# A change to a kernel

A Trainium2 kernel in Tile. Each change is traced through the code before it is run; then its result is given, and at the end why.

## The inputs

From the reference program:

~~~python
D_MODEL = 1024
BATCH = 1
SEQ = 256
DEPTH = 2
N_META = 16
BLOCK = 128
MLA_HEADS = 4
Q_LORA = 256
KV_LORA = 256
QK_NOPE = 128
QK_ROPE = 64
QK_HEAD = QK_NOPE + QK_ROPE
V_HEAD = 128
MLA_WIDTH = MLA_HEADS * V_HEAD
RET_HEADS = 4
RET_HEAD = 128
RET_WIDTH = RET_HEADS * RET_HEAD
MIX_WIDTH = MLA_WIDTH + RET_WIDTH
IN_SIZES = (Q_LORA, KV_LORA, QK_ROPE, RET_WIDTH, RET_WIDTH, RET_WIDTH, RET_WIDTH)
N_IN = sum(IN_SIZES)
D_FF = -(-(8 * D_MODEL) // (3 * 256)) * 256
ROPE_BASE = 10000.0
EPS = 1e-6
NEG_INF = -1e30
GRID_W = 64
CTX_LEN = 256
N_MIXERS = 3
N_POOL_LAYERS = len(range(0, DEPTH, N_MIXERS))
N_DIFF_LAYERS = len(range(1, DEPTH, N_MIXERS))
N_NAT_LAYERS = len(range(2, DEPTH, N_MIXERS))
D_FF_2 = ((8 * D_MODEL // 3 + 255) // 256) * 256
N_MOD = 9
POOL_WINDOWS = (2, 4, 8, 16)
POOL_GROUPS = len(POOL_WINDOWS)
POOL_GW = D_MODEL // POOL_GROUPS
DIFF_HEADS = 8
DIFF_HD = D_MODEL // DIFF_HEADS // 2
NAT_HEADS = 16
NAT_HD = D_MODEL // NAT_HEADS
def setup_inputs(seed=0):
    out = dict(first_inputs(seed))
    for name, value in second_inputs(seed + 1).items():
        if name != "x":
            out[name + "_2"] = value
    return out
def setup_inputs(seed=0):
    import zlib
    import numpy as np
    out = dict(_drawn_inputs(seed))
    spreads = {}
    factors = {'q_a_norm_g': 4.433,
     'q_norm_g': 4.878,
     'k_norm_g': 4.316,
     'mla_out_norm_g': 3.22,
     'ret_norm_g': 5.916,
     'ret_norm_b': 5.604,
     'ffn_norm_g': 3.307,
     'ada_b_2': 6.915,
     'pool_scale_2': 23.113,
     'diff_lam_2': 6.103,
     'diff_subln_g_2': 200.0,
     'ctx_2': 3.047,
     'norm_g_2': 4.728,
     'ffn_w_in_2': 2.729,
     'ffn_w_out_2': 2.731}
    for name, (base, spread) in spreads.items():
        noise = np.random.default_rng([zlib.crc32(name.encode()), seed]).standard_normal(out[name].shape)
        drawn = base * np.exp(spread * noise) if base else spread * noise
        out[name] = __import__('jax').numpy.asarray(drawn.astype(out[name].dtype))
    for name, factor in factors.items():
        out[name] = (out[name] * factor).astype(out[name].dtype)
    return out
~~~

## The kernel

This version passes the check below. Parts that the changes do not touch are left out, as marked.

~~~python
import math
import numpy as np
import concourse.bass as bass
import concourse.bacc as bacc
import concourse.tile as tile
from concourse import mybir
from concourse.bass_utils import run_bass_kernel_spmd
F32 = mybir.dt.float32
F32R = mybir.dt.float32r
AF = mybir.ActivationFunctionType
ALU = mybir.AluOpType
AX = mybir.AxisListType.X
PSUM = bass.MemoryType.PSUM
P = 128
D = 1024
KT = D // P
META = 16
SEQ = 256
L1 = META + SEQ
NTOK = META + SEQ + 256
FF = 2816
FT = FF // P
THIRDS = ((0, 8), (8, 16), (16, 22))
EPS = 1e-6
NEG = -1e30
LAM_INIT = 0.8 - 0.6 * math.exp(-0.3 * 1)
ZT = dict(ckv=0, cq=2, kpe=4, rk=5, rq=9, rv=13, rg=17)
NZ = 21
GAINS = [
# ... lines 30 to 32 left out
GOFF = {}
# ... lines 34 to 37 left out
NG = _o
def build(tc, nc, a):
    with (
        tc.tile_pool(name="const", bufs=1) as cp,
        tc.tile_pool(name="wraw", bufs=4) as wraw,
        tc.tile_pool(name="whi", bufs=4) as whi,
        tc.tile_pool(name="wlo", bufs=4) as wlo,
        tc.tile_pool(name="adaw", bufs=3) as adaw,
        tc.tile_pool(name="small", bufs=2) as small,
        tc.tile_pool(name="pd", bufs=3, space=PSUM) as pd,
        tc.tile_pool(name="pa", bufs=3, space=PSUM) as pa,
        tc.tile_pool(name="pst", bufs=1, space=PSUM) as pstat,
        tc.tile_pool(name="pada", bufs=1, space=PSUM) as pada,
    ):
        def const(name, shape):
            t = cp.tile(list(shape), F32, name=name)
            nc.scalar.dma_start(t, a[name])
            return t
        R = cp.tile([P, KT, NTOK], F32, name="R")
        for k in range(KT):
            nc.sync.dma_start(R[:, k, 0:L1], a["tok"][:, k, 0:L1])
        G = const("gains", [P, NG])
        ones = cp.tile([P, P], F32, name="ones")
        nc.vector.memset(ones, 1.0)
        eps = cp.tile([P, 1], F32, name="eps")
        nc.vector.memset(eps, EPS)
        sel = cp.tile([P, 4, P], F32, name="sel")
# ... lines 65 to 67 left out
        half = cp.tile([P, 32], F32, name="half")
        nc.gpsimd.memset(half, 0.0)
        nc.gpsimd.memset(half[0:64, :], 1.0)
        ident = cp.tile([P, P], F32, name="ident")
        cmat = cp.tile([P, P], F32, name="cmat")
        csil = cp.tile([P, KT, 32], F32, name="cpad")
        lamt = cp.tile([P, 4, 64], F32, name="lam")
        eps192 = cp.tile([P, 1], F32, name="eps192")
        nc.vector.memset(eps192, 192.0 * EPS)
        warm = cp.tile([P, 1], F32, name="warm")
        def sqrt_table(src):
            nc.scalar.activation(warm, src, AF.Sqrt, scale=0.0, bias=eps)
        sqrt_table(eps)
        mod = [cp.tile([P, 72, 2], F32, name=f"mod{i}") for i in range(2)]
        def g(name, i, rows=slice(0, P)):
            c = GOFF[name] + i
            return G[rows, c:c + 1]
        def psd():
            return pd.tile([P, 512], F32, name="psd")
        def psa():
            return pa.tile([P, 512], F32, name="psa")
        def wload(src, cols=1024, eng=None):
            r = wraw.tile([P, 1024], F32, name="wr")
            nc.sync.dma_start(r[:, :cols], src)
            h = whi.tile([P, 1024], F32R, name="wh")
            lo = wlo.tile([P, 1024], F32R, name="wl")
            split(r[:, :cols], h[:, :cols], lo[:, :cols], eng)
            return h, lo
        def wtile(w, i):
            return w[0][:, i * P:(i + 1) * P], w[1][:, i * P:(i + 1) * P]
        def mm3(ps, terms):
            n = len(terms)
            for i, ((ah, al), (bh, bl)) in enumerate(terms):
                nc.tensor.matmul(ps, ah, bh, start=(i == 0), stop=False)
                nc.tensor.matmul(ps, ah, bl, start=False, stop=False)
                nc.tensor.matmul(ps, al, bh, start=False, stop=(i == n - 1))
        def split(src, h, lo, eng=None):
            nc.scalar.copy(h, src)
            (eng or nc.vector).tensor_tensor(out=lo, in0=src, in1=h, op=ALU.subtract)
        def stt(out, in0, scalar, in1, op0, op1):
            nc.vector.scalar_tensor_tensor(out=out, in0=in0, scalar=scalar, in1=in1, op0=op0, op1=op1)
        def tt(out, in0, in1, op):
            nc.vector.tensor_tensor(out=out, in0=in0, in1=in1, op=op)
        def act(out, in_, func, **kw):
            nc.scalar.activation(out, in_, func, **kw)
        def rstd_of(pool, src, n, scale, bias=None):
            sd = pool.tile([P, L1], F32, name="sd")
            act(sd[:, :n], src, AF.Sqrt, scale=scale, bias=eps if bias is None else bias)
            rs = pool.tile([P, L1], F32, name="rs")
            nc.vector.reciprocal(rs[:, :n], sd[:, :n])
            return rs
        def norm_rstd(pool, c0, c1, eng=None):
            eng = eng or nc.gpsimd
            n = c1 - c0
            w = n // 4
            acc = pool.tile([P, L1], F32, name="acc")
            terms = [acc]
            for k in range(KT):
                sq = acc if k == 0 else pool.tile([P, L1], F32, name="sq")
                act(sq[:, :n], R[:, k, c0:c1], AF.Square)
                if k == KT - 1:
                    terms.append(sq)
                elif k > 0:
                    eng.tensor_tensor(out=acc[:, :n], in0=acc[:, :n], in1=sq[:, :n], op=ALU.add)
            ps = psa()
            for i, t in enumerate(terms):
                for q in range(4):
                    nc.tensor.matmul(ps[32 * q:32 * q + 32, :w], ones[:, :32], t[:, q * w:(q + 1) * w],
                                     start=(i == 0), stop=(i == 1))
            rs = rstd_of(pool, ps[:, :w], w, 1.0 / D)
            ps = psa()
            for q in range(4):
                nc.tensor.matmul(ps[:, q * w:(q + 1) * w], sel[:, q, :], rs[:, :w], start=True, stop=True)
            return ps
        def adab(i):
            return G[:, GOFF["adab"] + i * 72:GOFF["adab"] + (i + 1) * 72]
        def ada_units():
            for s in range(6):
                ps = pada.tile([P, 512], F32, name="psada")
                for k in range(KT):
                    for qh in range(2):
                        w = adaw.tile([P, 2, 384], F32, name="aw")
                        nc.sync.dma_start(w, a["ada_w0"][s, k, qh])
                        for qi in range(2):
                            q = qh * 2 + qi
                            nc.tensor.matmul(ps[32 * q:32 * q + 32, :384], csil[:, k, :], w[:, qi, :],
                                             start=(k == 0), stop=(k == KT - 1))
                    if k < KT - 1:
                        yield
                ev = small.tile([P, 512], F32, name="aev")
                nc.scalar.copy(ev[:, :384], ps[:, :384])
                pt = pada.tile([P, 512], F32, name="psada")
                for t in range(3):
                    nc.tensor.transpose(pt[:, t * P:(t + 1) * P], ev[:, t * P:(t + 1) * P], ident)
                for t in range(3):
                    j = s * 3 + t
                    bias = adab(0).rearrange("p (q j) -> p q j", q=4)[:, :, j:j + 1]
                    tt(mod[0].rearrange("p (q j) v -> p q j v", q=4)[:, :, j, :],
                       pt[:, t * P:(t + 1) * P].rearrange("p (q r) -> p q r", q=4)[:, :, 0:2],
                       bias.to_broadcast([P, 4, 2]), ALU.add)
                yield
        def ada_units_v(pool):
            for s in range(9):
                acc = pool.tile([P, 2, 1024], F32, name="vacc")
                for k in range(KT):
                    w = pool.tile([P, 1024], F32, name="vw", bufs=2)
                    nc.sync.dma_start(w, a["ada_w1"][s, k])
                    for v in range(2):
                        c = csil[:, k, v:v + 1]
                        if k == 0:
                            nc.vector.tensor_scalar(out=acc[:, v, :], in0=w, scalar1=c, scalar2=None, op0=ALU.mult)
                        else:
                            stt(acc[:, v, :], w, c, acc[:, v, :], ALU.mult, ALU.add)
                    if k < KT - 1:
                        yield
                ps = pada.tile([P, 512], F32, name="psada")
                for q in range(4):
                    nc.tensor.matmul(ps[32 * q:32 * q + 32, :], ones[:, :32],
                                     acc[:, q // 2, q % 2 * 512:q % 2 * 512 + 512], start=True, stop=True)
                ev = small.tile([P, 512], F32, name="aev")
                nc.scalar.copy(ev, ps)
                pt = pada.tile([P, 512], F32, name="psada")
                for t in range(4):
                    nc.tensor.transpose(pt[:, t * P:(t + 1) * P], ev[:, t * P:(t + 1) * P], ident)
                pv = pt.rearrange("p (t v h r) -> p t v h r", t=4, v=2, h=2)
                for v in range(2):
                    for h in range(2):
                        j = s * 8 + h * 4
                        tt(mod[1][:, j:j + 4, v], pv[:, :, v, h, 0], adab(1)[:, j:j + 4], ALU.add)
                yield
        units = {}
        left = [48, 72]
        def ada(i, n):
            n = min(n, left[i])
            if n > 0:
                with tc.high_priority(offset=0 if i else -200):
                    for _ in range(n):
                        next(units[i])
                left[i] -= n
        units[0] = ada_units()
        def rope_half(out, ps, cos, sin, c0, c1, pool):
            t1 = pool.tile([P, L1], F32, name="rt1")
            t2 = pool.tile([P, L1], F32, name="rt2")
            s = slice(c0, c1)
            n = c1 - c0
            tt(t1[:, s], ps[:, :n], cos[:, s], ALU.mult)
            tt(t2[0:64, s], ps[64:128, :n], sin[64:128, s], ALU.mult)
            tt(t2[64:128, s], ps[0:64, :n], sin[0:64, s], ALU.mult)
            nc.gpsimd.tensor_tensor(out=out, in0=t1[:, s], in1=t2[:, s], op=ALU.add)
        def head_stat(ps, h, n, terms):
            for i, (lhs, sq) in enumerate(terms):
                nc.tensor.matmul(ps[32 * h:32 * h + 32, :n], lhs, sq, start=(i == 0), stop=(i == len(terms) - 1))
        def bcast(rs, h, n):
            ps = psa()
            nc.tensor.matmul(ps[:, :n], sel[:, h, :], rs[:, :n], start=True, stop=True)
            return ps
        def block1_mix(l, tab, H, tables):
# ... lines 225 to 227 left out
            with (
                tc.tile_pool(name=f"mix{l}", bufs=1) as mp,
                tc.tile_pool(name=f"mt{l}", bufs=2) as mt,
            ):
                rs = norm_rstd(small, 0, L1, nc.vector if l == 0 else None)
                for k in range(KT):
                    t = mt.tile([P, L1], F32, name="ht")
                    stt(t, R[:, k, 0:L1], g("attn", l * 8 + k), rs[:, :L1], ALU.mult, ALU.mult)
                    split(t, Hh[:, k, :], Hl[:, k, :])
                def z(t, c0, c1):
                    w = wload(a["w_in"][l, t])
                    ps = psd()
                    mm3(ps[:, :c1 - c0], [(wtile(w, k), (Hh[:, k, c0:c1], Hl[:, k, c0:c1])) for k in range(KT)])
                    return ps
                def lora(t0, c0, gname):
                    n = L1 - c0
                    raw = mp.tile([P, 2, L1], F32, name="raw")
                    hi = mp.tile([P, 2, L1], F32R, name=f"hi_{gname}")
                    lo = mp.tile([P, 2, L1], F32R, name=f"lo_{gname}")
                    pst = pstat.tile([P, 512], F32, name="psst")
                    for i in range(2):
                        ps = z(t0 + i, c0, L1)
                        sq = mt.tile([P, L1], F32, name="ht")
# ... lines 251 to 254 left out
                    for i in range(2):
                        t = mt.tile([P, L1], F32, name="ht")
# ... lines 257 to 264 left out
                sqkp = mp.tile([P, L1], F32, name="sqkp")
                act(sqkp, ps[:, :L1], AF.Square)
                kr = mp.tile([64, L1], F32, name="kr")
                t1 = mt.tile([P, L1], F32, name="rt1")
                t2 = mt.tile([P, L1], F32, name="rt2")
# ... lines 270 to 273 left out
                gqk = mp.tile([P, 1], F32, name="gqk")
                tt(gqk, g("qn", l), g("kn", l), ALU.mult)
                wk = wload(a["w_kv_b"][l, 0])
                kn = [mp.tile([P, L1], F32, name=f"kn{h}") for h in range(4)]
                kp = [mp.tile([P, L1], F32, name=f"kp{h}") for h in range(2)]
                qn = [mp.tile([P, L1], F32, name=f"qn{h}") for h in range(4)]
                qp = [mp.tile([P, L1], F32, name=f"qp{h}") for h in range(4)]
                for h in range(4):
                    nc.gpsimd.memset(qp[h][hi_ if h % 2 == 0 else lo_, :], 0.0)
                pst = pstat.tile([P, 512], F32, name="psst")
                for h in range(4):
                    ps = psd()
                    mm3(ps[:, :L1], [(wtile(wk, h * 2 + k), (ckv[0][:, k, :], ckv[1][:, k, :])) for k in range(2)])
                    sq = mt.tile([P, L1], F32, name="sqh")
# ... lines 288 to 296 left out
                pst = pstat.tile([P, 512], F32, name="psst")
                for h in range(4):
# ... lines 299 to 304 left out
                    sq = mt.tile([P, L1], F32, name="sqh")
# ... lines 306 to 309 left out
                    sq2 = mt.tile([P, L1], F32, name="sqp")
                    act(sq2[:, :nq], ps[:, :nq], AF.Square)
                    t1 = mt.tile([P, L1], F32, name="rt1")
                    t2 = mt.tile([P, L1], F32, name="rt2")
# ... lines 314 to 318 left out
                sd = small.tile([P, L1], F32, name="sd")
# ... lines 320 to 323 left out
                rqt = mp.tile([P, 2, 4], F32, name="rqt")
                if l == 0:
                    nc.tensor.transpose(ps[0:META, 256:384], sd[:, 0:META], ident)
                    rqm = mp.tile([META, 4, 1], F32, name="rqm")
# ... lines 328 to 331 left out
                V = mp.tile([P, 3, 512], F32, name="V")
# ... lines 333 to 342 left out
                Yh = mp.tile([P, 4, L1], F32R, name="Yh")
                Yl = mp.tile([P, 4, L1], F32R, name="Yl")
                Y = ((Yh, Yl), (Hh, Hl))
                PT0 = [mp.tile([P, L1], F32, name=f"pt0_{h}") for h in range(4)]
                for h in range(4):
                    nc.gpsimd.memset(PT0[h], 0.0)
                if l == 0:
# ... lines 350 to 355 left out
                    sm = mp.tile(sh, F32, name="sm_m")
                    mx = mp.tile([META, 4, 1], F32, name="mx_m")
                    sl = mp.tile([META, 4, 1], F32, name="sl_m")
# ... lines 359 to 372 left out
                def out_t(pst, h, v0, v1, v2, p0, p12):
                    ps = psa()
                    nc.tensor.matmul(ps[:, 0:nq], v0, p0, start=True, stop=False)
                    nc.tensor.matmul(ps[:, META - c0:nq], v1, p12[:, 0:256], start=False, stop=False)
                    nc.tensor.matmul(ps[:, 144 - c0:nq], v2, p12[:, 256:384], start=False, stop=True)
                    o = mp.tile([P, L1], F32, name=f"oh{h}")
                    sq = mt.tile([P, L1], F32, name="sqh")
                    act(sq[:, :nq], ps[:, :nq], AF.Square)
                    nc.scalar.copy(o[:, :nq], ps[:, :nq])
                    head_stat(pst, h, nq, [(ones[:, :32], sq[:, :nq])])
                    return o
                os = []
                pst = pstat.tile([P, 512], F32, name="psst")
                for h in range(4):
# ... lines 387 to 390 left out
                    sm = mt.tile([P, 416], F32, name="sm")
                    nm = mt.tile([P, 2], F32, name="nm")
                    sl = mt.tile([P, 2], F32, name="sl")
# ... lines 394 to 398 left out
                    rl = mt.tile([P, 2], F32, name="rl")
# ... lines 400 to 410 left out
                    pt = mt.tile([P, 384], F32, name="pt")
# ... lines 412 to 416 left out
                for h in range(4):
                    ps = bcast(rs, h, nq)
                    t = mt.tile([P, L1], F32, name="ht")
                    stt(t[:, :nq], os[h][:, :nq], g("mlao", l * 4 + h), ps[:, :nq], ALU.mult, ALU.mult)
                    split(t[:, :nq], Yh[:, h, c0:], Yl[:, h, c0:])
                rkt = [mp.tile([P, L1], F32, name=f"rk{h}") for h in range(4)]
                rqq = [mp.tile([P, L1], F32, name=f"rq{h}") for h in range(4)]
                rgs = mp.tile([P, 4, L1], F32, name="rgs")
                Vr = [mp.tile([P, 384], F32, name=f"vr{h}") for h in range(4)]
                for hh in range(4):
                    for t in (5 + hh, 9 + hh, 13 + hh, 17 + hh):
# ... lines 428 to 435 left out
                        elif kind == 2:
                            ps = z(t, 0, L1)
                            f = mt.tile([P, L1], F32, name="ht")
                            nc.scalar.copy(f, ps[:, :L1])
                            pv = psa()
                            nc.tensor.matmul(pv[:, 0:128], f[:, 16:144], cmat, start=True, stop=True)
                            nc.tensor.matmul(pv[:, 128:256], f[:, 144:272], cmat, start=True, stop=True)
                            nc.tensor.matmul(pv[0:META, 256:384], f[:, 0:META], cmat, start=True, stop=True)
                            nc.gpsimd.memset(Vr[h][:, 256:384], 0.0)
                            nc.scalar.copy(Vr[h][:, 0:256], pv[:, 0:256])
                            nc.vector.tensor_copy(Vr[h][0:META, 256:384], pv[0:META, 256:384])
                        else:
                            ps = z(t, c0, L1)
                            act(rgs[:, h, c0:], ps[:, :nq], AF.Silu)
                if l == 0:
                    act(csil, csil, AF.Silu)
                ada(0, 4)
                def wout(half_):
                    yh, yl = Y[half_]
                    for mg in range(4):
                        w = wload(a["w_out"][l, half_, mg])
                        for mi in range(2):
                            m = mg * 2 + mi
                            ps = psd()
                            mm3(ps[:, :nq], [(wtile(w, mi * 4 + k), (yh[:, k, c0:], yl[:, k, c0:]))
                                             for k in range(4)])
                            tt(R[:, m, c0:L1], ps[:, :nq], R[:, m, c0:L1], ALU.add)
                        ada(0, 1)
                os = []
                pst = pstat.tile([P, 512], F32, name="psst")
                for h in range(4):
# ... lines 467 to 471 left out
                    st = mt.tile([P, 384], F32, name="pt")
                    tt(st[:, 0:256], ps[:, 0:256], dec[:, h, 0:256], ALU.mult)
                    tt(st[:, 256:384], ps[:, 256:384], dec[:, h, 0:128], ALU.mult)
                    tt(PT0[h][0:META, c0:], ps0[0:META, c0:L1], dec[0:META, h, c0:], ALU.mult)
                    os.append(out_t(pst, h, Vr[h][:, 256:384], Vr[h][:, 0:128], Vr[h][:, 128:256], PT0[h][:, c0:], st))
                rs = rstd_of(small, pst[:, :nq], nq, 1.0 / 128)
                for h in range(4):
                    ps = bcast(rs, h, nq)
                    t = mt.tile([P, L1], F32, name="ht")
                    stt(t[:, :nq], os[h][:, :nq], g("retg", l * 4 + h), ps[:, :nq], ALU.mult, ALU.mult)
                    t2 = mt.tile([P, L1], F32, name="rt2")
# ... lines 483 to 486 left out
        def gate_up(ws, hs, H, ht, c0, c1):
            n = c1 - c0
            pg, pu = psd(), psd()
            for ps, w in ((pg, ws[0]), (pu, ws[1])):
                mm3(ps[:, :n], [(wtile(w, k), (H[0][:, k, c0:c1], H[1][:, k, c0:c1])) for k in range(KT)])
            sg = ht.tile([P, 512], F32, name="sg")
            act(sg[:, :n], pg[:, :n], AF.Silu)
            hf = ht.tile([P, 512], F32, name="hf")
            tt(hf[:, :n], sg[:, :n], pu[:, :n], ALU.mult)
            split(hf[:, :n], hs[0][:, c0:c1], hs[1][:, c0:c1])
            return sg
        def block1_ffn(l, H):
            c0 = 0 if l == 0 else META
            with (
                tc.tile_pool(name=f"hid{l}", bufs=1) as hp,
                tc.tile_pool(name=f"ht{l}", bufs=2) as ht,
            ):
                rs = norm_rstd(small, c0, L1)
                n = L1 - c0
                for k in range(KT):
                    t = ht.tile([P, L1], F32, name="hn")
                    stt(t[:, c0:], R[:, k, c0:L1], g("ffn", l * 8 + k), rs[:, :n], ALU.mult, ALU.mult)
                    split(t[:, c0:], H[0][:, k, c0:], H[1][:, k, c0:])
                for j0, j1 in THIRDS:
                    hs = []
                    for j in range(j0, j1):
                        w = [wload(a["w_gate_up"][l, j, i]) for i in range(2)]
                        hs.append((hp.tile([P, L1], F32R, name=f"hh{j - j0}"), hp.tile([P, L1], F32R, name=f"hl{j - j0}")))
# ... lines 515 to 517 left out
                        if j % 3 != 2:
                            ada(0, 1)
                    for m in range(KT):
                        w = wload(a["w_down"][l, m, :, j0 * P:j1 * P], (j1 - j0) * P)
                        ps = psd()
                        mm3(ps[:, :n], [(wtile(w, jj), (hs[jj][0][:, c0:], hs[jj][1][:, c0:])) for jj in range(j1 - j0)])
                        tt(R[:, m, c0:L1], ps[:, :n], R[:, m, c0:L1], ALU.add)
        with tc.tile_pool(name="b1", bufs=1) as bp:
            tab = []
            for nm, sh in (("ropem", [P, L1]), ("cosr", [P, L1]), ("sinr", [P, L1]), ("dec", [P, 4, L1]),
                           ("mask", [P, L1])):
                tab.append(bp.tile(sh, F32, name=nm))
            def tables():
                for t, nm in zip(tab[:1] + [ident] + tab[1:] + [cmat, csil, lamt],
                                 ("ropem", "ident", "cosr", "sinr", "dec", "mask", "cmat", "cpad", "lam")):
                    nc.sync.dma_start(t, a[nm])
            H = (bp.tile([P, KT, L1], F32R, name="Hh"), bp.tile([P, KT, L1], F32R, name="Hl"))
            for l in range(2):
                block1_mix(l, tab, H, tables)
                if l == 0:
                    for k in range(KT):
                        nc.sync.dma_start(R[:, k, L1:], a["tok"][:, k, L1:])
                block1_ffn(l, H)
        off = (META, L1)
        def sect(i, s):
            return mod[i][:, s * 8:(s + 1) * 8, :]
        def block2(bp):
            ada(0, 48)
            Hh = bp.tile([P, KT, 512], F32R, name="H2h")
            Hl = bp.tile([P, KT, 512], F32R, name="H2l")
            H = (Hh, Hl)
            As = {}
            def scales(i, n):
                s = n * 3
                A = bp.tile([P, KT, 2], F32, name=f"A{i}{s}")
                gn = G[:, GOFF["n2"] + (i * 3 + n) * 8:GOFF["n2"] + (i * 3 + n + 1) * 8]
                for v in range(2):
                    stt(A[:, :, v], sect(i, s + 1)[:, :, v], 1.0, gn, ALU.add, ALU.mult)
                As[i, n] = A
            def norm2(i, n, v):
                s = n * 3
                A = As[i, n]
                o = off[v]
                rs = norm_rstd(small, o, o + 256)
                for k in range(KT):
                    t = nt_pool.tile([P, 256], F32, name="nt")
                    sh = mod[i][:, s * 8 + k, v:v + 1]
                    c = slice(v * 256, (v + 1) * 256)
                    stt(t, R[:, k, o:o + 256], A[:, k, v:v + 1], rs[:, :256], ALU.mult, ALU.mult)
                    if k % 2:
                        t2 = nt_pool.tile([P, 256], F32, name="nt2", bufs=2)
                        act(t2, t, AF.Identity, bias=sh)
                        split(t2, Hh[:, k, c], Hl[:, k, c], nc.gpsimd)
                    else:
                        act(Hh[:, k, c], t, AF.Identity, bias=sh)
                        stt(Hl[:, k, c], t, sh, Hh[:, k, c].bitcast(F32), ALU.add, ALU.subtract)
            def ffn(i, f, streams, nxt):
                n = f * 2
                hg = bp.tile([P, KT, 2], F32, name=f"hg{i}{f}")
                nc.vector.tensor_scalar(out=hg, in0=sect(i, n * 3 + 2), scalar1=0.5, scalar2=None, op0=ALU.mult)
                with (
                    tc.tile_pool(name=f"hid2{i}{f}", bufs=1) as hp,
                    tc.tile_pool(name=f"ht2{i}{f}", bufs=2) as ht,
                ):
                    nt = 256 * len(streams)
                    both = len(streams) == 2
                    for j0, j1 in THIRDS:
                        hs = []
                        def down(w, m, vs):
                            c0, c1 = vs[0] * 256, vs[-1] * 256 + 256
                            ps = psd()
                            mm3(ps[:, :c1 - c0], [(wtile(w, jj), (hs[jj][0][:, c0:c1], hs[jj][1][:, c0:c1]))
                                                  for jj in range(j1 - j0)])
                            for v in vs:
                                o = v * 256 - c0
                                r = R[:, m, off[v]:off[v] + 256]
                                stt(r, ps[:, o:o + 256], hg[:, m, v:v + 1], r, ALU.mult, ALU.add)
                        for j in range(j0, j1):
                            w = [wload(a["ffn_w_in"][i, f, j, q]) for q in range(2)]
                            hs.append((hp.tile([P, 512], F32R, name=f"hh{j - j0}"),
                                       hp.tile([P, 512], F32R, name=f"hl{j - j0}")))
                            if j == 0:
                                w0 = w
                            if j < 2 and both:
                                if j == 1:
                                    for v in range(2):
                                        for q, wq in enumerate((w0, w)):
                                            gate_up(wq, hs[q], H, ht, v * 256, v * 256 + 256)
                            else:
                                sg = gate_up(w, hs[-1], H, ht, 0, nt)
                                if j == FT - 1:
                                    sqrt_table(sg[:, 0:1])
                                if i == 0 and j < 16:
                                    ada(1, 3)
                        if i == 0 and f == 1 and j1 == FT:
                            ada(1, 72)
                            for q in range(3):
                                scales(1, q)
                        ws = []
                        for m in range(KT):
                            w = wload(a["ffn_w_out"][i, f, m, :, j0 * P:j1 * P], (j1 - j0) * P)
                            if j1 == FT and m >= 5 and both:
                                ws.append(w)
                                if m == KT - 1:
                                    for v in range(2):
                                        for q in range(3):
                                            down(ws[q], 5 + q, (v,))
                                        nxt(v)
                            else:
                                down(w, m, streams)
                    if not both:
                        nxt(0)
            def pool_mix(pp, nxt):
                pg = pp.tile([P, KT, 2], F32, name="pg")
# ... lines 632 to 634 left out
                def project(v):
                    if not w:
                        w.extend(wload(a["pool_w"][q]) for q in range(2))
                    for b in range(2):
                        uh = pp.tile([P, 1024], F32R, name=f"uh{b}")
                        ul = pp.tile([P, 1024], F32R, name=f"ul{b}")
                        for gp in range(2):
                            ps = psd()
                            for gi in range(2):
                                q = gp * 2 + gi
                                ts_ = slice(v * 256 + b * P, v * 256 + b * P + P)
                                mm3(ps[:, gi * 256:(gi + 1) * 256],
                                    [((Hh[:, q * 2 + k, ts_], Hl[:, q * 2 + k, ts_]),
                                      (w[gp][0][:, (gi * 2 + k) * 256:(gi * 2 + k + 1) * 256],
                                       w[gp][1][:, (gi * 2 + k) * 256:(gi * 2 + k + 1) * 256])) for k in range(2)])
                            c = slice(gp * 512, gp * 512 + 512)
                            split(ps, uh[:, c], ul[:, c])
                        U[v, b] = (uh, ul)
                def mix(v):
                    if not mw:
                        mw.extend(wload(a["pool_m"][q], 1024, nc.gpsimd) for q in range(2))
                    for m in range(KT):
                        q = m // 2
                        ps = psd()
                        c = slice(m * P, (m + 1) * P)
                        mm3(ps[:, :256], [((U[v, b][0][:, c], U[v, b][1][:, c]),
                                           (mw[q // 2][0][:, (q % 2 * 2 + b) * 256:(q % 2 * 2 + b + 1) * 256],
                                            mw[q // 2][1][:, (q % 2 * 2 + b) * 256:(q % 2 * 2 + b + 1) * 256]))
                                          for b in range(2)])
                        r = R[:, m, off[v]:off[v] + 256]
                        stt(r, ps[:, :256], pg[:, m, v:v + 1], r, ALU.mult, ALU.add)
                    nxt(v)
                return project, mix
            def diff_mix(nxt):
                with (
                    tc.tile_pool(name="dm", bufs=1) as dp,
                    tc.tile_pool(name="dt", bufs=2) as dt,
                ):
                    cos2 = dp.tile([P, SEQ], F32, name="cos2")
                    nc.scalar.dma_start(cos2, a["cos2"])
                    sin2 = dp.tile([P, SEQ], F32, name="sin2")
                    nc.scalar.dma_start(sin2, a["sin2"])
                    jm = dp.tile([P, 2], F32, name="jm")
                    nc.scalar.dma_start(jm, a["jm"])
                    pr = dp.tile([P, 2, 64], F32, name="lpr")
                    lv = lamt.rearrange("p (i j) d -> p i j d", j=2)
                    tt(pr, lv[:, :, 0, :], lv[:, :, 1, :], ALU.mult)
                    le = dp.tile([P, 2], F32, name="le")
                    nc.vector.tensor_reduce(out=le, in_=pr, axis=AX, op=ALU.add)
                    act(le, le, AF.Exp)
                    nlam = dp.tile([P, 1], F32, name="nlam")
                    stt(nlam, le[:, 1:2], -LAM_INIT, le[:, 0:1], ALU.add, ALU.subtract)
                    gsub = dp.tile([P, 1], F32, name="gsub")
                    nc.vector.tensor_scalar(out=gsub, in0=g("sub", 0), scalar1=1.0 - LAM_INIT, scalar2=None, op0=ALU.mult)
                    V = dp.tile([P, 4, 512], F32, name="Vd")
                    Yh = dp.tile([P, KT, SEQ], F32R, name="Ydh")
                    Yl = dp.tile([P, KT, SEQ], F32R, name="Ydl")
                    def rope2(out, ps):
                        t1 = dt.tile([P, SEQ], F32, name="dt1")
                        t2 = dt.tile([P, SEQ], F32, name="dt2")
                        tt(t1, ps[:, :SEQ], cos2, ALU.mult)
                        tt(t2[0:64], ps[64:128, :SEQ], sin2[64:128], ALU.mult)
                        tt(t2[64:128], ps[0:64, :SEQ], sin2[0:64], ALU.mult)
                        nc.gpsimd.tensor_tensor(out=out, in0=t1, in1=t2, op=ALU.add)
                    def vproj(half_):
                        ws = [wload(a["diff_v"][half_, c]) for c in range(4)]
                        for b in range(4):
                            ps = psd()
                            ts_ = slice(b * P, (b + 1) * P)
                            mm3(ps, [((Hh[:, k, ts_], Hl[:, k, ts_]),
                                      (ws[k // 2][0][:, k % 2 * 512:k % 2 * 512 + 512],
                                       ws[k // 2][1][:, k % 2 * 512:k % 2 * 512 + 512])) for k in range(KT)])
                            nc.scalar.copy(V[:, b, :], ps)
                    def wo(half_):
                        for mg in range(4):
                            w = wload(a["diff_o"][half_, mg])
                            for mi in range(2):
                                m = mg * 2 + mi
                                ps = psd()
                                mm3(ps[:, :SEQ], [(wtile(w, mi * 4 + k), (Yh[:, half_ * 4 + k, :], Yl[:, half_ * 4 + k, :]))
                                                  for k in range(4)])
                                r = R[:, m, off[0]:off[0] + 256]
                                stt(r, ps[:, :SEQ], mod[1][:, 5 * 8 + m, 0:1], r, ALU.mult, ALU.add)
                    hq, hp, os = {}, {}, {}
                    def qproj(h):
                        w = wload(a["diff_qk"][h, 0])
                        qj = dt.tile([P, 2, SEQ], F32, name="qj", bufs=4)
                        ps = psd()
                        mm3(ps[:, :SEQ], [(wtile(w, k), (Hh[:, k, 0:SEQ], Hl[:, k, 0:SEQ])) for k in range(KT)])
                        q = dt.tile([P, SEQ], F32, name="dq")
                        rope2(q, ps)
                        for j in range(2):
                            nc.scalar.activation(qj[:, j, :], q, AF.Copy, scale=jm[:, j:j + 1])
                        hq[h] = qj
                    def kproj(h):
                        qj = hq[h]
                        w = wload(a["diff_qk"][h, 1])
                        kt = dt.tile([P, 512], F32, name="kt", bufs=3)
                        ps = psd()
                        mm3(ps, [(wtile(w, k), (Hh[:, k, :], Hl[:, k, :])) for k in range(KT)])
                        rope2(kt[:, 0:SEQ], ps)
                        nc.scalar.copy(kt[:, SEQ:512], ps[:, SEQ:512])
                        hq[h] = (kt, qj)
                    def scores(h):
                        kt, qj = hq[h]
                        PT = dt.tile([P, 4, SEQ], F32, name="PT", bufs=3)
                        for b in range(2):
                            ex = []
                            sl = dt.tile([P, 2], F32, name="dsl")
                            nm = dt.tile([P, 2], F32, name="dnm")
                            for j in range(2):
# ... lines 746 to 748 left out
                                e = dt.tile([P, 512], F32, name=f"de{j}")
                                act(e, ps, AF.Exp, bias=nm[:, j:j + 1], accum_out=sl[:, j:j + 1])
                                ex.append(e)
                            rl = dt.tile([P, 2], F32, name="drl")
# ... lines 753 to 756 left out
                            ps = pada.tile([P, 512], F32, name="psada")
# ... lines 758 to 761 left out
                    def values(h):
                        ps = pstat.tile([P, 512], F32, name="psst")
                        for kb in range(4):
                            nc.tensor.matmul(ps[:, :SEQ], V[:, kb, h % 4 * P:(h % 4 + 1) * P], hp[h][:, kb, :],
                                             start=(kb == 0), stop=(kb == 3))
                        o = dt.tile([P, SEQ], F32, name=f"do{h % 4}", bufs=1)
                        sq = dt.tile([P, SEQ], F32, name=f"ds{h % 4}", bufs=1)
                        act(sq, ps[:, :SEQ], AF.Square)
                        nc.scalar.copy(o, ps[:, :SEQ])
                        os[h] = (o, sq)
                    def subln(half_):
                        pst = pstat.tile([P, 512], F32, name="psst")
                        for hh in range(4):
                            head_stat(pst, hh, SEQ, [(ones[:, :32], os[half_ * 4 + hh][1])])
                        rs = rstd_of(small, pst[:, :SEQ], SEQ, 1.0 / 128)
                        for hh in range(4):
                            h = half_ * 4 + hh
                            ps = bcast(rs, hh, SEQ)
                            t = dt.tile([P, SEQ], F32, name="dt1")
                            stt(t, os[h][0], gsub, ps[:, :SEQ], ALU.mult, ALU.mult)
                            split(t, Yh[:, h, :], Yl[:, h, :])
# ... lines 783 to 811 left out
            def final(_):
                ps = norm_rstd(small, META, L1)
                with tc.tile_pool(name="fin", bufs=1) as fp:
                    for k in range(KT):
                        t = fp.tile([P, SEQ], F32, name=f"ot{k}")
                        stt(t, R[:, k, META:L1], g("fin", k), ps[:, :SEQ], ALU.mult, ALU.mult)
                        (nc.sync if k % 2 else nc.scalar).dma_start(a["out"][:, k], t)
            def nxt(i, n):
                return lambda v: norm2(i, n, v)
            with tc.tile_pool(name="nt", bufs=3) as nt_pool:
                for n in range(3):
                    scales(0, n)
                with tc.tile_pool(name="adav", bufs=1) as av:
                    units[1] = ada_units_v(av)
                    for v in range(2):
                        norm2(0, 0, v)
                    with tc.tile_pool(name="pm", bufs=1) as pp:
                        project, mix = pool_mix(pp, nxt(0, 2))
                        def enter(v):
                            if v == 1:
                                project(0)
                            norm2(0, 1, v)
                        ffn(0, 0, (0, 1), enter)
# ... lines 835 to 837 left out
                    ffn(0, 1, (0, 1), nxt(1, 0))
                ffn(1, 0, (0, 1), nxt(1, 1))
                diff_mix(nxt(1, 2))
                ffn(1, 1, (0,), final)
        with tc.tile_pool(name="b2", bufs=1) as bp:
            block2(bp)
def _cols(v):
    v = np.asarray(v)
    return v.reshape(-1, P).T
def _tiles(w):
    k, m = w.shape
    return w.reshape(k // P, P, m // P, P).transpose(2, 1, 0, 3).reshape(m // P, P, k)
def _layout(i):
# ... lines 851 to 873 left out
    def proj(w):
        return w.reshape(2, 4, P, 4, 2, P).transpose(0, 3, 2, 4, 1, 5).reshape(2, 4, P, 1024)
    o["w_out"] = np.stack([proj(f["w_out"][l]) for l in range(2)])
    def gu(w):
        return w.reshape(KT, P, 2, FT, P).transpose(3, 2, 1, 0, 4).reshape(FT, 2, P, 1024)
    def dn(w):
        return w.reshape(FT, P, KT, P).transpose(2, 1, 0, 3).reshape(KT, P, FF)
    o["w_gate_up"] = np.stack([gu(f["w_gate_up"][l]) for l in range(2)])
    o["w_down"] = np.stack([dn(f["w_down"][l]) for l in range(2)])
    o["ffn_w_in"] = np.stack([np.stack([gu(f["ffn_w_in_2"][l, s]) for s in range(2)]) for l in range(2)])
    o["ffn_w_out"] = np.stack([np.stack([dn(f["ffn_w_out_2"][l, s]) for s in range(2)]) for l in range(2)])
    o["ada_w0"] = f["ada_w_2"][0].reshape(KT, P, 2, 2, 6, 384).transpose(4, 0, 2, 1, 3, 5)
    o["ada_w1"] = f["ada_w_2"][1].reshape(KT, P, 9, 1024).transpose(2, 0, 1, 3)
    o["pool_w"] = (f["pool_w_2"][0].reshape(2, 2, 2, P, 256).transpose(0, 3, 1, 2, 4).reshape(2, P, 1024))
    wqkv = f["diff_w_qkv_2"][0]
    dims = []
# ... lines 890 to 924 left out
    def angles(n, dim, base):
        inv = (f32(base) ** (-np.arange(0, dim, 2, dtype=f32) / f32(dim))).astype(f32)
        return (np.arange(n, dtype=f32)[:, None] * inv[None, :]).astype(f32).astype(np.float64)
# ... lines 928 to 959 left out
def kernel(**inputs):
    data = _layout(inputs)
# ... lines 962 to 964 left out
    for name, v in data.items():
        v = np.ascontiguousarray(v)
        arrays[f"in_{name}_dram"] = v
        args[name] = nc.dram_tensor(f"in_{name}_dram", v.shape, mybir.dt.from_np(v.dtype), kind="ExternalInput").ap()
    args["out"] = nc.dram_tensor("out_0_dram", (P, KT, SEQ), F32, kind="ExternalOutput").ap()
# ... lines 970 to 975 left out
~~~

## The check

Each version is built for the chip and then run in the instruction-level simulator with its race detector on. The run must end, and the outputs must be finite and agree with the reference within bounds. A version can fail by a data race, a semaphore race, a deadlock, NaN or inf, wrong values, a read of memory that it has not written, or a refusal by the build. The simulator fills memory that was never written with NaN and refuses most reads of bytes that still belong to an earlier tile. Tile gives a tile its slot at its first write; tiles of one tag take their slots in the order in which the code first writes them, while other ready work may be reordered; a deadlock over slots is found when the kernel is built.

## Change 1, to the kernel above

~~~diff
--- before.py
+++ after.py
@@ -42,7 +42,6 @@
         tc.tile_pool(name="wraw", bufs=4) as wraw,
         tc.tile_pool(name="whi", bufs=4) as whi,
         tc.tile_pool(name="wlo", bufs=4) as wlo,
-        tc.tile_pool(name="adaw", bufs=3) as adaw,
         tc.tile_pool(name="small", bufs=2) as small,
         tc.tile_pool(name="pd", bufs=3, space=PSUM) as pd,
         tc.tile_pool(name="pa", bufs=3, space=PSUM) as pa,
@@ -141,40 +140,22 @@
             return ps
         def adab(i):
             return G[:, GOFF["adab"] + i * 72:GOFF["adab"] + (i + 1) * 72]
-        def ada_units():
-            for s in range(6):
-                ps = pada.tile([P, 512], F32, name="psada")
-                for k in range(KT):
-                    for qh in range(2):
-                        w = adaw.tile([P, 2, 384], F32, name="aw")
-                        nc.sync.dma_start(w, a["ada_w0"][s, k, qh])
-                        for qi in range(2):
-                            q = qh * 2 + qi
-                            nc.tensor.matmul(ps[32 * q:32 * q + 32, :384], csil[:, k, :], w[:, qi, :],
-                                             start=(k == 0), stop=(k == KT - 1))
-                    if k < KT - 1:
-                        yield
-                ev = small.tile([P, 512], F32, name="aev")
-                nc.scalar.copy(ev[:, :384], ps[:, :384])
-                pt = pada.tile([P, 512], F32, name="psada")
-                for t in range(3):
-                    nc.tensor.transpose(pt[:, t * P:(t + 1) * P], ev[:, t * P:(t + 1) * P], ident)
-                for t in range(3):
-                    j = s * 3 + t
-                    bias = adab(0).rearrange("p (q j) -> p q j", q=4)[:, :, j:j + 1]
-                    tt(mod[0].rearrange("p (q j) v -> p q j v", q=4)[:, :, j, :],
-                       pt[:, t * P:(t + 1) * P].rearrange("p (q r) -> p q r", q=4)[:, :, 0:2],
-                       bias.to_broadcast([P, 4, 2]), ALU.add)
-                yield
-        def ada_units_v(pool):
-            for s in range(9):
+        def ada_units(i, pool, groups):
+            for s in groups:
                 acc = pool.tile([P, 2, 1024], F32, name="vacc")
                 for k in range(KT):
                     w = pool.tile([P, 1024], F32, name="vw", bufs=2)
-                    nc.sync.dma_start(w, a["ada_w1"][s, k])
+                    nc.sync.dma_start(w, a["ada_w"][i, s, k])
                     for v in range(2):
                         c = csil[:, k, v:v + 1]
-                        if k == 0:
+                        if v == 1 and i == 0:
+                            if k == 0:
+                                act(acc[:, v, :], w, AF.Copy, scale=c)
+                            else:
+                                p = pool.tile([P, 1024], F32, name="vp", bufs=2)
+                                act(p, w, AF.Copy, scale=c)
+                                nc.gpsimd.tensor_tensor(out=acc[:, v, :], in0=acc[:, v, :], in1=p, op=ALU.add)
+                        elif k == 0:
                             nc.vector.tensor_scalar(out=acc[:, v, :], in0=w, scalar1=c, scalar2=None, op0=ALU.mult)
                         else:
                             stt(acc[:, v, :], w, c, acc[:, v, :], ALU.mult, ALU.add)
@@ -193,18 +174,8 @@
                 for v in range(2):
                     for h in range(2):
                         j = s * 8 + h * 4
-                        tt(mod[1][:, j:j + 4, v], pv[:, :, v, h, 0], adab(1)[:, j:j + 4], ALU.add)
+                        tt(mod[i][:, j:j + 4, v], pv[:, :, v, h, 0], adab(i)[:, j:j + 4], ALU.add)
                 yield
-        units = {}
-        left = [48, 72]
-        def ada(i, n):
-            n = min(n, left[i])
-            if n > 0:
-                with tc.high_priority(offset=0 if i else -200):
-                    for _ in range(n):
-                        next(units[i])
-                left[i] -= n
-        units[0] = ada_units()
         def rope_half(out, ps, cos, sin, c0, c1, pool):
             t1 = pool.tile([P, L1], F32, name="rt1")
             t2 = pool.tile([P, L1], F32, name="rt2")
@@ -449,7 +420,6 @@
                             act(rgs[:, h, c0:], ps[:, :nq], AF.Silu)
                 if l == 0:
                     act(csil, csil, AF.Silu)
-                ada(0, 4)
                 def wout(half_):
                     yh, yl = Y[half_]
                     for mg in range(4):
@@ -460,7 +430,6 @@
                             mm3(ps[:, :nq], [(wtile(w, mi * 4 + k), (yh[:, k, c0:], yl[:, k, c0:]))
                                              for k in range(4)])
                             tt(R[:, m, c0:L1], ps[:, :nq], R[:, m, c0:L1], ALU.add)
-                        ada(0, 1)
                 os = []
                 pst = pstat.tile([P, 512], F32, name="psst")
                 for h in range(4):
@@ -500,7 +469,9 @@
             with (
                 tc.tile_pool(name=f"hid{l}", bufs=1) as hp,
                 tc.tile_pool(name=f"ht{l}", bufs=2) as ht,
+                tc.tile_pool(name=f"ada{l}", bufs=1) as av,
             ):
+                units = ada_units(0, av, range(0, 4) if l == 0 else range(4, 9))
                 rs = norm_rstd(small, c0, L1)
                 n = L1 - c0
                 for k in range(KT):
@@ -515,8 +486,10 @@
                         sg = gate_up(w, hs[-1], H, ht, c0, L1)
                         if j == FT - 1:
                             sqrt_table(sg[:, 0:1])
-                        if j % 3 != 2:
-                            ada(0, 1)
+                        if j >= 2:
+                            next(units, None)
+                            if j % 4 < (2 if l == 0 else 3):
+                                next(units, None)
                     for m in range(KT):
                         w = wload(a["w_down"][l, m, :, j0 * P:j1 * P], (j1 - j0) * P)
                         ps = psd()
@@ -542,7 +515,6 @@
         def sect(i, s):
             return mod[i][:, s * 8:(s + 1) * 8, :]
         def block2(bp):
-            ada(0, 48)
             Hh = bp.tile([P, KT, 512], F32R, name="H2h")
             Hl = bp.tile([P, KT, 512], F32R, name="H2l")
             H = (Hh, Hl)
@@ -571,7 +543,7 @@
                     else:
                         act(Hh[:, k, c], t, AF.Identity, bias=sh)
                         stt(Hl[:, k, c], t, sh, Hh[:, k, c].bitcast(F32), ALU.add, ALU.subtract)
-            def ffn(i, f, streams, nxt):
+            def ffn(i, f, streams, nxt, units=None):
                 n = f * 2
                 hg = bp.tile([P, KT, 2], F32, name=f"hg{i}{f}")
                 nc.vector.tensor_scalar(out=hg, in0=sect(i, n * 3 + 2), scalar1=0.5, scalar2=None, op0=ALU.mult)
@@ -608,9 +580,9 @@
                                 if j == FT - 1:
                                     sqrt_table(sg[:, 0:1])
                                 if i == 0 and j < 16:
-                                    ada(1, 3)
+                                    for _ in range(3):
+                                        next(units, None)
                         if i == 0 and f == 1 and j1 == FT:
-                            ada(1, 72)
                             for q in range(3):
                                 scales(1, q)
                         ws = []
@@ -822,7 +794,7 @@
                 for n in range(3):
                     scales(0, n)
                 with tc.tile_pool(name="adav", bufs=1) as av:
-                    units[1] = ada_units_v(av)
+                    units = ada_units(1, av, range(9))
                     for v in range(2):
                         norm2(0, 0, v)
                     with tc.tile_pool(name="pm", bufs=1) as pp:
@@ -831,11 +803,11 @@
                             if v == 1:
                                 project(0)
                             norm2(0, 1, v)
-                        ffn(0, 0, (0, 1), enter)
+                        ffn(0, 0, (0, 1), enter, units)
                         mix(0)
                         project(1)
                         mix(1)
-                    ffn(0, 1, (0, 1), nxt(1, 0))
+                    ffn(0, 1, (0, 1), nxt(1, 0), units)
                 ffn(1, 0, (0, 1), nxt(1, 1))
                 diff_mix(nxt(1, 2))
                 ffn(1, 1, (0,), final)
@@ -882,8 +854,7 @@
     o["w_down"] = np.stack([dn(f["w_down"][l]) for l in range(2)])
     o["ffn_w_in"] = np.stack([np.stack([gu(f["ffn_w_in_2"][l, s]) for s in range(2)]) for l in range(2)])
     o["ffn_w_out"] = np.stack([np.stack([dn(f["ffn_w_out_2"][l, s]) for s in range(2)]) for l in range(2)])
-    o["ada_w0"] = f["ada_w_2"][0].reshape(KT, P, 2, 2, 6, 384).transpose(4, 0, 2, 1, 3, 5)
-    o["ada_w1"] = f["ada_w_2"][1].reshape(KT, P, 9, 1024).transpose(2, 0, 1, 3)
+    o["ada_w"] = f["ada_w_2"].reshape(2, KT, P, 9, 1024).transpose(0, 3, 1, 2, 4)
     o["pool_w"] = (f["pool_w_2"][0].reshape(2, 2, 2, P, 256).transpose(0, 3, 1, 2, 4).reshape(2, P, 1024))
     wqkv = f["diff_w_qkv_2"][0]
     dims = []
~~~

### Trace

1. The hunks, in order.
   - Pools: `adaw` (3 slots of 3072 bytes) is removed.
   - `ada_units`: the two generators become `ada_units(i, pool, groups)`. It uses tags `vacc`, `vw` and the new `vp`, PSUM tag `psada`, and `small` tag `aev`. For `i == 0`, `v == 1`, the multiply goes to the Scalar engine and the add to GpSimd.
   - Evacuation: the target becomes `mod[i][:, j:j + 4, v]` with `adab(i)`.
   - `units`, `left`, `ada` and the high-priority wrapper go.
   - `block1_mix`: `ada(0, 4)` and `ada(0, 1)` go.
   - `block1_ffn`: a pool `ada{l}` is added, with a generator over groups 0..3 (l = 0) or 4..8 (l = 1), driven by `next(units, None)` under `j >= 2`.
   - `block2`: `ada(0, 48)` goes.
   - `ffn`: takes `units`; three `next` calls replace `ada(1, 3)`; `ada(1, 72)` goes.
   - Callers: `ada_units(1, av, range(9))` is passed to `ffn(0, 0)` and `ffn(0, 1)`.
   - `_layout`: one array `ada_w` replaces two.

2. Layout. `f["ada_w_2"].reshape(2, KT, P, 9, 1024).transpose(0, 3, 1, 2, 4)` has shape (2, 9, 8, 128, 1024). `a["ada_w"][i, s, k]` is [128, 1024], which matches `w`. For i = 1 it equals the old `ada_w1[s, k]`. The argument loop over `data.items()` declares it by name. The indices are right.

3. One group by hand. At k = 0, `acc[:, 0, :]` is written by `tensor_scalar` and `acc[:, 1, :]` by `act(..., AF.Copy, scale=c)`. At k = 1..7 the first is updated by `stt`, the second by `act(p, ...)` and a GpSimd add. Both halves of `acc` are written before they are read. GpSimd touches only `acc` and `p`, both SBUF, which respects the rule in the Trainium skill's "PSUM — Partial Sum Buffer" that GpSimd has no PSUM access. A [P, 1] scale with `AF.Copy` also appears in `qproj`. These operands are legal.

4. The reduction. Four matmuls with `ones[:, :32]` write quadrants 0, 32, 64 and 96, each a single start/stop group over 512 columns. After the transposes, `pv[:, :, v, h, 0]` gives four columns, so group s fills mod columns s*8 .. s*8+7. Nine groups are needed to fill all 72.

5. Does `mod[0]`'s bias or the `csil` order break? `tables()` loads `cpad` and `act(csil, csil, AF.Silu)` stands in `block1_mix` for l == 0, ahead of `block1_ffn(0)`. `G` is a constant load. The inputs are in place before the first unit.

6. Space. The new pool holds `vacc` 8192 bytes, `vw` 2 x 4096 and `vp` 2 x 4096: 24576 bytes during `block1_ffn`, against 9216 removed. The large residents there are R 16896, weight pools 49152, H 17408, hidden tiles 17408, tables near 8.7 KiB, `ht` near 10.4 KiB, `small` near 13 KiB. The sum stays far below the roughly 208 KiB usable. In `block2`, layer 1 never creates `vp`, so the total there drops. No shortage.

7. `psada` has one slot. Within a group, `ps` is read by the copy to `ev` before `pt` is first written, and `pt` is read before the next group's `ps`. `ps` is now created only after k = 7, so no bank stays open between yields. No slot cycle appears.

8. How many `next` calls finish a generator? Each group yields after k = 0..6 (`if k < KT - 1: yield`), seven times, and once after the evacuation. That makes 8 calls per group, the eighth of which executes k = 7, the matmuls, the transposes and the writes to `mod`.

9. The calls for l = 0. `THIRDS` covers j = 0..21. j = 0 and 1 make none. j = 2..21 make one each: 20. The extra call needs `j % 4 < 2`: j = 4, 5, 8, 9, 12, 13, 16, 17, 20, 21, which is 10. The total is 30. Groups 0..3 need 4 x 8 = 32. Calls 1..24 finish groups 0, 1 and 2; calls 25..30 perform k = 0..5 of group 3. The two remaining calls, k = 6 and the evacuation, are never made.

10. The calls for l = 1. The base is again 20. `j % 4 < 3` excludes 3, 7, 11, 15 and 19, leaving 15 extra. The total is 35, against 5 x 8 = 40 for groups 4..8. Calls 1..32 finish groups 4..7; calls 33..35 do k = 0..2 of group 8.

11. Is there a drain elsewhere? The pre-change lines 515 to 517 appear in the hunk's context (`sg = gate_up(...)`, the `sqrt_table` test), so they hide no call. `units` is local to `block1_ffn`, and after the j loop the visible code only does the `w_down` products. The new generator for layer 1 writes `mod[1]`. The old guarantee `ada(0, 48)` at the head of `block2` is deleted. Nothing else writes `mod[0]`, so columns 24..31 and 64..71 remain unwritten.

12. Who reads them? `norm2(0, 1, v)` has s = 3 and takes `sh = mod[i][:, s * 8 + k, v:v + 1]`, columns 24..31, as bias or `stt` scalar. `ffn(0, 1)` computes `hg` from `sect(0, 8)`, columns 64..71. Both are live: the first feeds `H` and then `project`, the second scales the residual into R. `scales(0, n)` reads sections 1, 4 and 7, which are complete.

13. What do the bytes hold? `mod0` sits in `const` with `bufs=1`, open for the whole kernel, and the tile has its slot from the writes of groups 0..2. It belongs to no other tile, so ownership is not violated. The missing columns keep the memory's NaN fill. The reads take NaN into `Hh`, `Hl` and `hg`, then R.

14. Layer 1's count. In `ffn` the calls sit in the `else` branch, so j = 2..15 give 14 x 3 = 42 per call of `ffn`, 84 over two, against 9 x 8 = 72. They finish before `scales(1, q)`, and extra calls return None. `mod[1]` is complete.

15. Weighing. The shortfall of steps 9 and 10 is fixed at trace time and independent of schedule. No race, deadlock or space refusal was found ahead of it. The two unfinished groups should surface as NaN from the unwritten columns of `mod[0]`. The same fault could be reported as a read of unwritten memory, but the tile is allocated and partly written, so the NaN itself is the likelier first sign. Forecast: NaN on the way.

Verdict before the run: it produces NaN or inf (chance of passing: 3 in 100).

### Result

The version read memory that it had not written, or went out of bounds.

~~~text
RuntimeError: Attempt to read data for sbuf tensor mod0_114 (id: 18) accessed memory that's uninitialized
~~~

## Trying a fix

Steps 9 to 12 found it: `mod0_114` is `mod[0]`, and the uninitialized bytes are those two groups' columns, reported as an uninitialized read rather than step 15's NaN. A repair must run the 2 and 5 missing calls before pool `ada{l}` closes; a drain there does so.

~~~diff
--- before.py
+++ after.py
@@ -496,4 +496,6 @@
                         mm3(ps[:, :n], [(wtile(w, jj), (hs[jj][0][:, c0:], hs[jj][1][:, c0:])) for jj in range(j1 - j0)])
                         tt(R[:, m, c0:L1], ps[:, :n], R[:, m, c0:L1], ALU.add)
+                for _ in units:
+                    pass
         with tc.tile_pool(name="b1", bufs=1) as bp:
             tab = []
~~~

The loop exhausts each generator while its pool is open, so groups 3 and 8 write columns 24..31 and 64..71 before `block2` reads them. No new tile tag or byte is added, and the earlier calls keep their places. The tail uses `psada`, `vacc` and `aev` in the same order as earlier groups. What remains is a fault in `block2` that the stopped run hid; the matching layout and the complete count for layer 1 make that unlikely. Chance of passing: 92 in 100.

The patched version passed the check.

The run confirms that the drain `for _ in units:` cures the fault and that no second fault that the check reports stood behind it; the patched version was not run on a chip. It keeps the whole change, giving up only the spread of the last 2 and 5 calls, which now follow the last `w_down` products in program order. The `for m in range(KT)` loop, 24 passes per layer, is another place for them, which was not tried.

## Why change 1 failed

The deciding rule, that unwritten bytes may as a rule not be read as a bias, an `stt` scalar or a `tensor_scalar` input, comes from the check and the message. Before the change `ada(0, 48)` at the head of `block2` stood as the guarantee for these reads: it would make whatever calls were left, however many the earlier loops had made. `next(units, None)` gives no sign of unfinished work. The code settles that a chip would be harmed: it would use leftover bytes as the shift in section 3 and the gate in section 8.

The trace in hindsight. The forecast was right about the cause and wrong about the first sign. Steps 8 to 12 decide it, and their counts hold on recount.

Step 13 is false where it says "The reads take NaN into `Hh`, `Hl` and `hg`, then R"; the run stopped at the read itself. Step 15 is false in "the NaN itself is the likelier first sign"; the read was refused although the tile was allocated and partly written. Step 15 had named that report as the alternative, so the result settles this doubt. Step 14's 84 against 72 holds. The pass of the patched version is consistent with steps 6 and 7, which found no space or slot fault.

To carry over. When a generator's work is spread over loop iterations by `next(units, None)` and no final drain follows, count the calls against the yields for each layer, then map every unfinished group to the columns it leaves unwritten and to their readers.
